# A change to a kernel

A Trainium2 kernel in Tile. Each change is traced through the code before it is run; then its result is given, and at the end why.

## The inputs

From the reference program:

~~~python
D_MODEL = 2048
BATCH = 1
SEQ = 256
DEPTH = 2
MIX_WIDTH = D_MODEL
HEAD_DIM = 128
Q_BLOCK = 128
SB_WIDTH = MIX_WIDTH // 2
SB_HEADS = SB_WIDTH // HEAD_DIM
SC_WIDTH = MIX_WIDTH - SB_WIDTH
SC_GROUPS = SC_WIDTH // HEAD_DIM
CONV_WIDTH = 3
CHUNK = 128
SG_WIDTH = MIX_WIDTH // 2
SG_GROUP_DIM = 128
SG_GROUPS = SG_WIDTH // SG_GROUP_DIM
FOX_WIDTH = MIX_WIDTH - SG_WIDTH
FOX_HEADS = FOX_WIDTH // HEAD_DIM
IN_AB = 3 * SB_WIDTH + 3 * SC_WIDTH
IN_CD = 2 * SG_WIDTH + 3 * FOX_WIDTH + FOX_HEADS
D_FF = 5632
EPS = 1e-6
kernel_name = "hybrid_stickbreak_shortconv_chunkgmlp_fox_block"
_drawn_inputs = setup_inputs
def setup_inputs(seed: int = 0) -> dict:
    key = jax.random.key(seed)
    ks = iter(jax.random.split(key, 32))
    f32 = jnp.float32
    def w(shape, fan_in):
        return jax.random.normal(next(ks), shape, f32) * (fan_in ** -0.5)
    def gain(n):
        return 1.0 + 0.02 * jax.random.normal(next(ks), (n,), f32)
    inp = {}
    inp["x"] = jax.random.normal(next(ks), (BATCH, SEQ, D_MODEL), f32)
    inp["l0_mix_norm_g"] = gain(D_MODEL)
    inp["l0_w_in"] = w((D_MODEL, IN_AB), D_MODEL)
    inp["l0_sc_conv_w"] = w((CONV_WIDTH, SC_WIDTH), CONV_WIDTH)
    inp["l0_w_out"] = w((MIX_WIDTH, D_MODEL), MIX_WIDTH)
    inp["l0_ffn_norm_g"] = gain(D_MODEL)
    inp["l0_ffn_up"] = w((D_MODEL, 2 * D_FF), D_MODEL)
    inp["l0_ffn_conv_w"] = w((CONV_WIDTH, 2 * D_FF), CONV_WIDTH)
    inp["l0_ffn_down"] = w((D_FF, D_MODEL), D_FF)
    inp["l1_mix_norm_g"] = gain(D_MODEL)
    inp["l1_w_in"] = w((D_MODEL, IN_CD), D_MODEL)
    inp["l1_fox_b_f"] = 1.0 + 0.5 * jax.random.normal(next(ks), (FOX_HEADS,), f32)
    inp["l1_sg_w"] = w((SG_GROUPS, CHUNK, CHUNK), CHUNK)
    inp["l1_sg_b"] = 1.0 + 0.1 * jax.random.normal(next(ks), (SG_GROUPS, CHUNK), f32)
    inp["l1_sg_norm_g"] = gain(SG_WIDTH)
    inp["l1_w_out"] = w((MIX_WIDTH, D_MODEL), MIX_WIDTH)
    inp["l1_ffn_norm_g"] = gain(D_MODEL)
    inp["l1_ffn_up"] = w((D_MODEL, 2 * D_FF), D_MODEL)
    inp["l1_ffn_conv_w"] = w((CONV_WIDTH, 2 * D_FF), CONV_WIDTH)
    inp["l1_ffn_down"] = w((D_FF, D_MODEL), D_FF)
    inp["final_norm_g"] = gain(D_MODEL)
    return inp
def setup_inputs(seed=0):
    import zlib
    import numpy as np
    out = dict(_drawn_inputs(seed))
    spreads = {}
    factors = {'l0_ffn_norm_g': 4.036,
     'l1_mix_norm_g': 4.796,
     'l1_sg_norm_g': 72.167,
     'l1_ffn_norm_g': 23.494,
     'final_norm_g': 23.655,
     'l1_sg_b': 2.948,
     'l1_fox_b_f': 2.993}
    for name, (base, spread) in spreads.items():
        noise = np.random.default_rng([zlib.crc32(name.encode()), seed]).standard_normal(out[name].shape)
        drawn = base * np.exp(spread * noise) if base else spread * noise
        out[name] = __import__('jax').numpy.asarray(drawn.astype(out[name].dtype))
    for name, factor in factors.items():
        out[name] = (out[name] * factor).astype(out[name].dtype)
    return out
~~~

## The kernel

This version passes the check below.

~~~python
import math
from collections import deque
from contextlib import ExitStack
import concourse.bass as bass
import concourse.tile as tile
from concourse import mybir
from concourse._compat import with_exitstack
F32 = mybir.dt.float32
F32R = mybir.dt.float32r
BF16 = mybir.dt.bfloat16
AF = mybir.ActivationFunctionType
ALU = mybir.AluOpType
AX = mybir.AxisListType
P = 128
T = 256
D = 2048
KD = D // P
DFF = 5632
HD = 128
NEG = -3.0e38
EPS = 1e-6
QSCALE = HD ** -0.5
GELU_C = math.sqrt(2.0 / math.pi)
RAW_BUFS = 5
HI_BUFS = 4
LO_BUFS = 4
ACT_BUFS = 18
T1_BUFS = 20
T2_BUFS = 4
MM_BUFS = 5
AT_BUFS = 3
HP = 400
START = [("x", 0), ("w", 0), ("x", 1), ("w", 1), ("x", 2), ("w", 2), ("x", 3), ("w", 3)]
@with_exitstack
def trunk(
    ctx: ExitStack,
    tc: tile.TileContext,
    x,
    l0_mix_norm_g,
    l0_w_in,
    l0_sc_conv_w,
    l0_w_out,
    l0_ffn_norm_g,
    l0_ffn_up,
    l0_ffn_conv_w,
    l0_ffn_down,
    l1_mix_norm_g,
    l1_w_in,
    l1_fox_b_f,
    l1_sg_w,
    l1_sg_b,
    l1_sg_norm_g,
    l1_w_out,
    l1_ffn_norm_g,
    l1_ffn_up,
    l1_ffn_conv_w,
    l1_ffn_down,
    final_norm_g,
    out,
):
    nc = tc.nc
    cp = ctx.enter_context(tc.tile_pool(name="cp", bufs=1))
    rawp = ctx.enter_context(tc.tile_pool(name="rawp", bufs=RAW_BUFS))
    hip = ctx.enter_context(tc.tile_pool(name="hip", bufs=HI_BUFS))
    lop = ctx.enter_context(tc.tile_pool(name="lop", bufs=LO_BUFS))
    actp = ctx.enter_context(tc.tile_pool(name="actp", bufs=ACT_BUFS))
    t1p = ctx.enter_context(tc.tile_pool(name="t1p", bufs=T1_BUFS))
    t2p = ctx.enter_context(tc.tile_pool(name="t2p", bufs=T2_BUFS))
    smp = ctx.enter_context(tc.tile_pool(name="smp", bufs=8))
    mmp = ctx.enter_context(tc.tile_pool(name="mmp", bufs=MM_BUFS, space=bass.MemoryType.PSUM))
    atp = ctx.enter_context(tc.tile_pool(name="atp", bufs=AT_BUFS, space=bass.MemoryType.PSUM))
    uid = [0]
    def nm(s):
        uid[0] += 1
        return f"{s}_{uid[0]}"
    def t1(s="t"):
        return t1p.tile([P, T], F32, tag="t1", name=nm(s))
    def t2(s="u"):
        return t2p.tile([P, 768], F32, tag="t2", name=nm(s))
    def at(s="at"):
        return atp.tile([P, 512], F32, tag="at", name=nm(s))
    def small(w=1):
        return smp.tile([P, 8], F32, tag="sm", name=nm("sm"))[:, :w]
    ident = cp.tile([P, P], F32, name="ident")
    nc.gpsimd.memset(ident, 1.0)
    nc.gpsimd.affine_select(out=ident, in_=ident, pattern=[[-1, P]], compare_op=ALU.is_equal,
                            fill=0.0, base=0, channel_multiplier=1)
    ones = cp.tile([P, P], F32, name="ones")
    nc.gpsimd.memset(ones, 1.0)
    nc.scalar.activation(small(2), ones[:, :2], AF.Sqrt)
    nones = cp.tile([P, P], F32, name="nones")
    nc.gpsimd.memset(nones, -1.0)
    ntri = cp.tile([P, P], F32, name="ntri")
    nc.gpsimd.affine_select(out=ntri, in_=nones, pattern=[[-1, P]], compare_op=ALU.is_ge,
                            fill=0.0, base=0, channel_multiplier=1)
    ntri_r = cp.tile([P, P], F32R, name="ntri_r")
    nc.vector.tensor_copy(ntri_r, ntri)
    nones_r = cp.tile([P, P], F32R, name="nones_r")
    nc.vector.tensor_copy(nones_r, nones)
    idb = cp.tile([P, P], BF16, name="idb")
    nc.vector.tensor_copy(idb, ident)
    m01 = cp.tile([P, P], F32, name="m01")
    nc.gpsimd.affine_select(out=m01, in_=ones, pattern=[[1, P]], compare_op=ALU.is_gt,
                            fill=0.0, base=0, channel_multiplier=-1)
    zb = cp.tile([P, P], BF16, name="zb")
    nc.gpsimd.memset(zb, 0.0)
    sb_neg = cp.tile([P, P], BF16, name="sb_neg")
    nc.gpsimd.affine_select(out=sb_neg, in_=zb, pattern=[[1, P]], compare_op=ALU.is_gt,
                            fill=NEG, base=0, channel_multiplier=-1)
    fx_neg = cp.tile([P, P], BF16, name="fx_neg")
    nc.gpsimd.affine_select(out=fx_neg, in_=zb, pattern=[[-1, P]], compare_op=ALU.is_ge,
                            fill=NEG, base=0, channel_multiplier=1)
    g0row = cp.tile([KD, P], F32, name="g0row")
    nc.scalar.dma_start(g0row, l0_mix_norm_g.rearrange("(r p) -> r p", p=P))
    NV = 4 * KD + 8 + 24
    vrow = cp.tile([NV, P], F32, name="vrow")
    g0 = cp.tile([P, KD], F32, name="g0")
    vec = cp.tile([P, NV], F32, name="vec")
    def gcol(i, kt):
        if i == 0:
            return g0[:, kt:kt + 1]
        return vec[:, (i - 1) * KD + kt:(i - 1) * KD + kt + 1]
    def sgn(g):
        return vec[:, 4 * KD + g:4 * KD + g + 1]
    def scw(k, g):
        c = 4 * KD + 8 + k * 8 + g
        return vec[:, c:c + 1]
    waiting, active, limit = deque(), [], [1]
    def tick():
        while waiting and len(active) < limit[0]:
            active.append(waiting.popleft())
        for t in list(active):
            if next(t, 0) == 0:
                active.remove(t)
    def drain():
        while waiting or active:
            tick()
    def rsqrt_of(dst, ss, scale, mk):
        v = mk()
        nc.vector.tensor_scalar(out=v, in0=ss, scalar1=scale[0], scalar2=scale[1], op0=ALU.mult, op1=ALU.add)
        s = mk()
        nc.scalar.activation(s, v, AF.Sqrt)
        r = mk()
        nc.vector.reciprocal(r, s)
        nc.vector.tensor_mul(s, r, r)
        nc.vector.tensor_mul(s, s, v)
        nc.vector.tensor_scalar(out=s, in0=s, scalar1=-0.5, scalar2=1.5, op0=ALU.mult, op1=ALU.add)
        nc.vector.tensor_mul(dst, r, s)
    res = [cp.tile([P, T], F32, tag=f"res{k}", name=f"res{k}") for k in range(KD)]
    sq = cp.tile([P, T], F32, name="sq")
    rstd = cp.tile([P, T], F32, name="rstd")
    rtok = cp.tile([P, 2], F32, name="rtok")
    xg = [None] * KD
    def square(kt):
        sqt = sq if kt == 0 else t1("sqt")
        nc.scalar.activation(sqt, res[kt], AF.Square)
        if kt:
            nc.vector.tensor_add(sq, sq, sqt)
    def make_xg(src, kt, i):
        xg[kt] = cp.tile([P, 2, T], F32R, tag=f"xg{kt}", name=nm("xg"))
        nc.scalar.activation(xg[kt][:, 0, :], src, AF.Copy, scale=gcol(i, kt))
        nc.vector.scalar_tensor_tensor(out=xg[kt][:, 1, :], in0=src, scalar=gcol(i, kt),
                                       in1=xg[kt][:, 0, :].bitcast(F32), op0=ALU.mult, op1=ALU.subtract)
    def norm_task(delay, tokens):
        for _ in range(delay):
            yield 1
        ps = at("ss")
        nc.tensor.matmul(ps[:, :T], lhsT=ones, rhs=sq, start=True, stop=True)
        rsqrt_of(rstd, ps[:, :T], (1.0 / D, EPS), lambda: t1("rs"))
        if tokens:
            for b in range(2):
                d = t1("dg")[:, :P]
                nc.vector.scalar_tensor_tensor(out=d, in0=rstd[:, b * P:(b + 1) * P], scalar=1.0, in1=ident,
                                               op0=ALU.mult, op1=ALU.mult, accum_out=rtok[:, b:b + 1])
    def load(w, r0, col0, halves=False):
        raw = rawp.tile([P, 4, 512], F32, tag="raw", name=nm("raw"))
        src = w[r0:r0 + 512, col0:col0 + 512].rearrange("(k p) n -> p k n", p=P)
        if halves:
            step = 1 if halves == 2 else 2
            for k in range(0, 4, step):
                nc.sync.dma_start(raw[:, k:k + step], src[:, k:k + step])
        else:
            nc.sync.dma_start(raw, src)
        return raw
    def split(rawv, shape=(2, 512), parts=1):
        hi = hip.tile([P, *shape], F32R, tag="hi", name=nm("hi"))
        lo = lop.tile([P, *shape], F32R, tag="lo", name=nm("lo"))
        step = shape[0] // parts
        for i in range(0, shape[0], step):
            c = slice(i, i + step)
            nc.scalar.copy(hi[:, c], rawv[:, c])
            nc.vector.tensor_tensor(out=lo[:, c], in0=rawv[:, c], in1=hi[:, c].bitcast(F32), op=ALU.subtract)
        return hi, lo
    def mm2(ps, hi, lo, a, start, stop):
        nc.tensor.matmul(ps, lhsT=hi, rhs=a.rearrange("p s t -> p (s t)"), start=start, stop=False)
        nc.tensor.matmul(ps[:, :T], lhsT=lo, rhs=a[:, 0, :], start=False, stop=stop)
    def new_ps():
        return mmp.tile([P, 512], F32, tag="mm", name=nm("mm"))
    early = []
    def gemm(w, row0, col0, acts, order=None, pre=None):
        nj = len(acts) // 4
        order = order or list(range(nj))
        pss = [new_ps() for _ in range(4)]
        for j in order:
            if pre and j == 0:
                pre(0)
            by_row = pre is not None and j < 3
            raw = early[j] if pre else load(w, row0 + j * 512, col0)
            for h in range(2):
                if by_row:
                    hi, lo = split(raw[:, 2 * h:2 * h + 2, :], parts=2 if j == 0 else 1)
                    ns, ks = range(4), range(2)
                else:
                    hi, lo = split(raw[:, :, h * 256:(h + 1) * 256], (4, 256))
                    ns, ks = range(2), range(4)
                for n in ns:
                    for k in ks:
                        m, kt = (n, j * 4 + 2 * h + k) if by_row else (2 * h + n, j * 4 + k)
                        mm2(pss[m], hi[:, k, n * P:(n + 1) * P], lo[:, k, n * P:(n + 1) * P],
                            acts[kt], kt == order[0] * 4, kt == order[-1] * 4 + 3)
                tick()
                if pre and h == 0 and j < 3:
                    pre(j + 1)
        return pss
    def gemm_tok(w, col0):
        pss = [new_ps() for _ in range(2)]
        for j in range(4):
            raw = load(w, j * 512, col0)
            for h in range(2):
                hi, lo = split(raw[:, 2 * h:2 * h + 2, :])
                for k in range(2):
                    kt = j * 4 + h * 2 + k
                    for b in range(2):
                        ah = xg[kt][:, 0, b * P:(b + 1) * P]
                        al = xg[kt][:, 1, b * P:(b + 1) * P]
                        nc.tensor.matmul(pss[b], lhsT=ah, rhs=hi[:, k, :], start=(kt == 0), stop=False)
                        nc.tensor.matmul(pss[b], lhsT=ah, rhs=lo[:, k, :], start=False, stop=False)
                        nc.tensor.matmul(pss[b], lhsT=al, rhs=hi[:, k, :], start=False, stop=(kt == KD - 1))
                tick()
        outs = []
        for b in range(2):
            y = actp.tile([P, 512], F32, tag="act", name=nm("vt"))
            nc.scalar.activation(y, pss[b], AF.Copy, scale=rtok[:, b:b + 1])
            outs.append(y)
        return outs
    def split_act(src):
        a = actp.tile([P, 2, T], F32R, tag="act", name=nm("act"))
        nc.scalar.copy(a[:, 0, :], src)
        nc.vector.tensor_tensor(out=a[:, 1, :], in0=src, in1=a[:, 0, :].bitcast(F32), op=ALU.subtract)
        return a
    def evac(ps, scale=None):
        y = t1("y")
        with tc.high_priority(offset=HP):
            nc.scalar.copy(y, ps[:, T:])
            nc.vector.tensor_tensor(out=y, in0=ps[:, :T], in1=y, op=ALU.add)
        if scale is None:
            nc.vector.tensor_mul(y, y, rstd)
        else:
            nc.vector.scalar_tensor_tensor(out=y, in0=y, scalar=scale, in1=rstd, op0=ALU.mult, op1=ALU.mult)
        return y
    def proj(w, col0, scale=None, pre=None):
        return [evac(ps, scale) for ps in gemm(w, 0, col0, xg, pre=pre)]
    def conv3(y, wc):
        a = t1("cv")
        nc.scalar.activation(a, y, AF.Copy, scale=wc(2))
        nc.vector.scalar_tensor_tensor(out=a[:, 1:], in0=y[:, :T - 1], scalar=wc(1), in1=a[:, 1:],
                                       op0=ALU.mult, op1=ALU.add)
        nc.vector.scalar_tensor_tensor(out=a[:, 2:], in0=y[:, :T - 2], scalar=wc(0), in1=a[:, 2:],
                                       op0=ALU.mult, op1=ALU.add)
        return a
    def add_res(w, row0, acts, done=None, order=None):
        for g in range(4):
            pss = gemm(w, row0, g * 512, acts, order)
            for n, ps in enumerate(pss):
                kt = g * 4 + n
                with tc.high_priority(offset=HP):
                    nc.vector.tensor_add(res[kt], ps[:, :T], res[kt])
                    nc.vector.tensor_add(res[kt], ps[:, T:], res[kt])
                if done:
                    done(kt)
    def to_norm(i):
        def done(kt):
            make_xg(res[kt], kt, i)
            square(kt)
        return done
    def attend(pA, pB, v, h):
        po = at("po")
        nc.tensor.matmul(po[:, :T], lhsT=v[0][:, h * P:(h + 1) * P], rhs=pA, start=True, stop=False)
        nc.tensor.matmul(po[:, P:T], lhsT=v[1][:, h * P:(h + 1) * P], rhs=pB, start=False, stop=True)
        a = actp.tile([P, 2, T], F32R, tag="act", name=nm("act"))
        nc.scalar.copy(a[:, 0, :], po[:, :T])
        nc.vector.tensor_tensor(out=a[:, 1, :], in0=po[:, :T], in1=a[:, 0, :].bitcast(F32), op=ALU.subtract)
        return a
    mm = nc.tensor.matmul
    def stick(dst, idx, qs, ks, v, h0):
        zA, zB = at("zA"), at("zB")
        A = zA.rearrange("p (h t) -> p h t", h=2)
        B = zB[:, :T].rearrange("p (h t) -> p h t", h=2)
        zB = zB[:, :T]
        flags = dict(skip_group_check=True)
        for i in range(2):
            mm(A[:, i, :], lhsT=ks[h0 + i][:, :P], rhs=qs[h0 + i], start=(i == 0), stop=True, **flags)
            mm(B[:, i, :], lhsT=ks[h0 + i][:, P:T], rhs=qs[h0 + i][:, P:T], start=(i == 0), stop=True, **flags)
        e, sp = t2("e"), t2("sp")
        mask = m01.unsqueeze(1).to_broadcast([P, 2, P])
        for z, c in ((zA, slice(0, 512)), (zB, slice(512, 768))):
            nc.scalar.activation(e[:, c], z, AF.Abs)
            nc.scalar.activation(e[:, c], e[:, c], AF.Exp, scale=-1.0)
            nc.scalar.activation(e[:, c], e[:, c], AF.Ln, bias=ones[:, 0:1])
            nc.vector.scalar_tensor_tensor(out=sp[:, c], in0=z, scalar=0.0, in1=e[:, c], op0=ALU.max, op1=ALU.add)
        spA = sp[:, :512].rearrange("p (h t) -> p h t", h=2)
        spB = sp[:, 512:].rearrange("p (h t) -> p h t", h=2)
        nc.vector.tensor_mul(spA[:, :, :P], spA[:, :, :P], mask)
        nc.vector.tensor_mul(spB, spB, mask)
        parts = []
        for c in (slice(0, 512), slice(512, 768)):
            hi = actp.tile([P, 512], F32R, tag="act", name=nm("sh"))[:, :c.stop - c.start]
            lo = actp.tile([P, 512], F32R, tag="act", name=nm("sl"))[:, :c.stop - c.start]
            nc.scalar.copy(hi, sp[:, c])
            nc.vector.tensor_tensor(out=lo, in0=sp[:, c], in1=hi.bitcast(F32), op=ALU.subtract)
            parts.append((hi, lo))
        yield 1
        yield 1
        yield 1
        yield 1
        for x_ in parts[0]:
            mm(zA, lhsT=ntri_r, rhs=x_, start=False, stop=False, **flags)
        for x_ in parts[1]:
            mm(A[:, :, P:], lhsT=nones_r, rhs=x_, start=False, stop=False, **flags)
            mm(zB, lhsT=ntri_r, rhs=x_, start=False, stop=False, **flags)
        for i in range(2):
            mm(A[:, i, :P], lhsT=idb, rhs=sb_neg, start=False, stop=True, **flags)
            mm(B[:, i, :], lhsT=idb, rhs=sb_neg, start=False, stop=True, **flags)
        nc.scalar.activation(e[:, :512], zA, AF.Exp)
        nc.scalar.activation(e[:, 512:], zB, AF.Exp)
        yield 1
        yield 1
        for i in range(2):
            dst[idx + i] = attend(e[:, i * T:(i + 1) * T], e[:, 512 + i * P:512 + (i + 1) * P], v, h0 + i)
            yield 1
    xr = x.rearrange("(b p) d -> p b d", p=P)
    xcs = [[], [], [], []]
    for what, j in START:
        if what == "w":
            early.append(load(l0_w_in, j * 512, 0, 2 if j == 0 else j < 3))
            continue
        for b in range(2):
            t = actp.tile([P, 512], F32, tag="act", name=nm("xin"))
            nc.sync.dma_start(t, xr[:, b, j * 512:(j + 1) * 512])
            xcs[j].append(t)
    def bring_x(j):
        xc = xcs[j]
        if j == 0:
            pv = at("pv")
            nc.tensor.transpose(pv[:, :KD], g0row, ident[:KD, :KD])
            nc.vector.tensor_copy(g0, pv[:, :KD])
        for k in range(4):
            kt = j * 4 + k
            px = at("px")
            for b in range(2):
                nc.tensor.transpose(px[:, b * P:(b + 1) * P], xc[b][:, k * P:(k + 1) * P], ident)
            make_xg(px[:, :T], kt, 0)
            if k % 2:
                nc.scalar.copy(res[kt], px[:, :T])
            else:
                nc.vector.tensor_copy(res[kt], px[:, :T])
        token_squares(j, xc)
        if j == 3:
            active.append(first_norm())
    sst = cp.tile([P, 2, 4], F32, name="sst")
    def token_squares(j, xc):
        for b in range(2):
            junk = actp.tile([P, 512], F32, tag="act", name=nm("junk"))
            nc.scalar.activation(junk, xc[b], AF.Square, accum_out=sst[:, b, j:j + 1])
    def first_norm():
        yield 1
        ss = small(2)
        nc.vector.tensor_reduce(out=ss, in_=sst, axis=AX.X, op=ALU.add)
        rsqrt_of(rtok, ss, (1.0 / D, EPS), lambda: small(2))
        yield 1
        ps = at("ss")
        for b in range(2):
            d = t1("dg")[:, :P]
            nc.vector.tensor_scalar(out=d, in0=ident, scalar1=rtok[:, b:b + 1], scalar2=None, op0=ALU.mult)
            nc.tensor.matmul(ps[:, b * P:(b + 1) * P], lhsT=ones, rhs=d, start=(b == 0), stop=True,
                             skip_group_check=True)
        nc.scalar.copy(rstd, ps[:, :T])
        yield 1
    def vectors():
        for i, g in enumerate([l0_ffn_norm_g, l1_mix_norm_g, l1_ffn_norm_g, final_norm_g]):
            nc.scalar.dma_start(vrow[i * KD:(i + 1) * KD, :], g.rearrange("(r p) -> r p", p=P))
        nc.scalar.dma_start(vrow[4 * KD:4 * KD + 8, :], l1_sg_norm_g.rearrange("(r p) -> r p", p=P))
        nc.scalar.dma_start(vrow[4 * KD + 8:NV, :], l0_sc_conv_w.rearrange("k (r p) -> (k r) p", p=P))
        yield 1
        yield 1
        yield 1
        pv = at("pv")
        nc.tensor.transpose(pv[:, :NV], vrow, ident[:NV, :NV])
        nc.vector.tensor_copy(vec, pv[:, :NV])
    mix = [None] * KD
    for g in range(2):
        qs = proj(l0_w_in, g * 512, QSCALE, pre=bring_x if g == 0 else None)
        if g == 0:
            waiting.append(vectors())
        ks = proj(l0_w_in, 1024 + g * 512)
        v = gemm_tok(l0_w_in, 2048 + g * 512)
        if g == 0:
            nc.scalar.activation(small(2), rstd[:, :2], AF.Ln)
        for h in (0, 2):
            waiting.append(stick(mix, g * 4 + h, qs, ks, v, h))
    for g in range(2):
        gc = proj(l0_w_in, 4096 + g * 512)
        hin = proj(l0_w_in, 5120 + g * 512)
        cvs = []
        for n in range(4):
            nc.vector.tensor_mul(hin[n], hin[n], gc[n])
            cvs.append(conv3(hin[n], lambda k: scw(k, g * 4 + n)))
        gb = proj(l0_w_in, 3072 + g * 512)
        for n in range(4):
            nc.vector.tensor_mul(cvs[n], cvs[n], gb[n])
            mix[8 + g * 4 + n] = split_act(cvs[n])
    drain()
    add_res(l0_w_out, 0, mix, to_norm(1))
    active.append(norm_task(3, False))
    NF = DFF // P
    def conv_weights(cw, conv_w):
        rows = []
        for k in range(3):
            row = t1p.tile([P, T], F32, tag="t1", name=nm("cwr"))[:2 * NF, :P]
            nc.scalar.dma_start(row, conv_w[k].rearrange("(r p) -> r p", p=P))
            rows.append(row)
        yield 1
        yield 1
        for k in range(3):
            pt = at("cwt")
            nc.tensor.transpose(pt[:, :2 * NF], rows[k], ident[:2 * NF, :2 * NF])
            nc.scalar.copy(cw[:, k, :], pt[:, :2 * NF])
    def ffn(w_up, conv_w, w_down, done, before=lambda: None):
        cw = cp.tile([P, 3, 2 * NF], F32, tag="cw", name=nm("cw"))
        active.append(conv_weights(cw, conv_w))
        mid = {}
        def up(gi):
            sg = []
            for n, y in enumerate(proj(w_up, gi * 512)):
                c = gi * 4 + n
                a = conv3(y, lambda k: cw[:, k, c:c + 1])
                nc.scalar.activation(a, a, AF.Silu)
                sg.append(a)
            for n, y in enumerate(proj(w_up, DFF + gi * 512)):
                c = gi * 4 + n
                a = conv3(y, lambda k: cw[:, k, NF + c:NF + c + 1])
                nc.vector.tensor_mul(a, a, sg[n])
                mid[c] = split_act(a)
        chunks = [[0, 1], [2, 3], [4, 5], [6, 7], [8, 9, 10]]
        def down(ci):
            ch = chunks[ci]
            k0 = ch[0] * 4
            add_res(w_down, k0 * P, [mid[k0 + i] for i in range(4 * len(ch))],
                    done if ci == len(chunks) - 1 else None)
        for ci, ch in enumerate(chunks):
            for i, gi in enumerate(ch):
                up(gi)
                if ci > 0 and i == 1:
                    if ci == len(chunks) - 1:
                        before()
                    down(ci - 1)
        down(len(chunks) - 1)
    wT = cp.tile([P, 8, P], F32, name="wT")
    sgb = cp.tile([P, 8, P], F32, name="sgb")
    fb = cp.tile([8, 1], F32, name="fb")
    late = {}
    limit[0] = 2
    def bring_gates():
        fraw = rawp.tile([P, 4, 512], F32, tag="raw", name="fraw")
        fr = fraw.rearrange("p a (b c) -> p (a b) c", c=P)
        nc.vector.tensor_scalar(out=fr, in0=rstd[:, :P].unsqueeze(1).to_broadcast([P, KD, P]), scalar1=0.0,
                                scalar2=None, op0=ALU.mult)
        nc.scalar.dma_start(fr[:, :, :8], l1_w_in[:, 5120:5128].rearrange("(k p) n -> p k n", p=P))
        nc.scalar.dma_start(fb, l1_fox_b_f.rearrange("(p o) -> p o", o=1))
        late["fr"] = fr
    ffn(l0_ffn_up, l0_ffn_conv_w, l0_ffn_down, to_norm(2), bring_gates)
    active.append(norm_task(3, True))
    def gate_weights():
        sgw = rawp.tile([P, 4, 512], F32, tag="raw", name="sgw")
        sgr = sgw.rearrange("p a b -> p (a b)")
        nc.vector.tensor_copy(sgr[:, :8], rstd[:, :8])
        nc.scalar.dma_start(sgr[:, :1024].rearrange("p (g s) -> p g s", g=8), l1_sg_w.rearrange("g t s -> t g s"))
        nc.scalar.dma_start(sgb, bass.AP(tensor=l1_sg_b.tensor, offset=l1_sg_b.offset,
                                         ap=[[0, P], [P, 8], [1, P]]))
        yield 1
        yield 1
        for g4 in range(2):
            pt = at("wt")
            for g in range(4):
                nc.tensor.transpose(pt[:, g * P:(g + 1) * P], sgr[:, (g4 * 4 + g) * P:(g4 * 4 + g + 1) * P], ident)
            w4 = wT[:, g4 * 4:g4 * 4 + 4, :]
            nc.scalar.copy(w4, pt.rearrange("p (g t) -> p g t", g=4))
            nc.gpsimd.affine_select(out=w4, in_=w4, pattern=[[0, 4], [1, P]], compare_op=ALU.is_ge,
                                    fill=0.0, base=0, channel_multiplier=-1)
            yield 1
    Lc = cp.tile([P, T], F32R, name="Lc")
    Rc = cp.tile([P, T], F32R, name="Rc")
    hsel = cp.tile([P, 8], F32, name="hsel")
    def forget():
        fr = late["fr"]
        for _ in range(8):
            yield 1
        pf = at("pf")
        for j in range(2):
            hl = hip.tile([P, 8, P], F32R, tag="hi", name=nm("fw"))
            fj = fr[:, j * 8:(j + 1) * 8, :]
            nc.scalar.copy(hl, fj)
            nc.vector.tensor_tensor(out=hl[:, :, 32:40], in0=fj[:, :, :8], in1=hl[:, :, :8].bitcast(F32),
                                    op=ALU.subtract)
            for k in range(8):
                kt = j * 8 + k
                nc.tensor.matmul(pf, lhsT=hl[:, k, :], rhs=xg[kt].rearrange("p s t -> p (s t)"),
                                 start=(kt == 0), stop=(kt == KD - 1))
            yield 1
        ft = t1("ft")[:8, :]
        nc.scalar.copy(ft, pf[32:40, :T])
        nc.vector.tensor_tensor(out=ft, in0=pf[:8, T:], in1=ft, op=ALU.add)
        nc.vector.tensor_tensor(out=ft, in0=pf[:8, :T], in1=ft, op=ALU.add)
        nc.vector.tensor_tensor(out=ft, in0=ft, in1=rstd[:8, :], op=ALU.mult)
        nc.vector.tensor_scalar(out=ft, in0=ft, scalar1=fb, scalar2=None, op0=ALU.add)
        fe = t1("fe")[:8, :]
        nc.scalar.activation(small(2), rstd[:, :2], AF.Ln)
        nc.scalar.activation(fe, ft, AF.Abs)
        nc.scalar.activation(fe, fe, AF.Exp, scale=-1.0)
        nc.scalar.activation(fe, fe, AF.Ln, bias=ones[:8, 0:1])
        nc.vector.scalar_tensor_tensor(out=ft, in0=ft, scalar=0.0, in1=fe, op0=ALU.min, op1=ALU.subtract)
        nc.gpsimd.memset(fe, 0.0)
        cT = t1("cT")[:8, :]
        nc.vector.tensor_tensor_scan(out=cT, data0=ft, data1=fe, initial=0.0, op0=ALU.add, op1=ALU.add)
        nc.gpsimd.memset(Lc.bitcast(F32), 1.0)
        nc.gpsimd.memset(Rc.bitcast(F32), 1.0)
        nc.scalar.copy(Lc[0:8, :], cT)
        ch = Lc[0:8, :].bitcast(F32)
        nc.vector.tensor_tensor(out=Lc[32:40, :], in0=cT, in1=ch, op=ALU.subtract)
        nc.scalar.activation(Rc[64:72, :], cT, AF.Copy, scale=-1.0)
        nc.vector.tensor_tensor(out=Rc[96:104, :], in0=ch, in1=cT, op=ALU.subtract)
        nc.vector.tensor_add(hsel, ident[:, 0:8], ident[:, 32:40])
        nc.vector.tensor_add(hsel, hsel, ident[:, 64:72])
        nc.vector.tensor_add(hsel, hsel, ident[:, 96:104])
    def fox(dst, idx, hh, qT, kT, v, h):
        L = t1p.tile([P, T], F32R, tag="t1", name=nm("L"))
        nc.scalar.activation(L, Lc.bitcast(F32), AF.Copy, scale=hsel[:, hh:hh + 1])
        yield 1
        s = at("s")
        A, B = s[:, 0:T], s[:, T:384]
        mm(A, lhsT=qT[:, P:T], rhs=kT, start=True, stop=False, skip_group_check=True)
        mm(B, lhsT=qT[:, :P], rhs=kT[:, :P], start=False, stop=False, skip_group_check=True)
        mm(A, lhsT=L[:, P:T], rhs=Rc, start=False, stop=False, skip_group_check=True)
        mm(B, lhsT=L[:, :P], rhs=Rc[:, :P], start=False, stop=False, skip_group_check=True)
        mm(A[:, P:T], lhsT=idb, rhs=fx_neg, start=False, stop=True, skip_group_check=True)
        mm(B, lhsT=idb, rhs=fx_neg, start=False, stop=True, skip_group_check=True)
        m = small(2)
        nc.vector.tensor_reduce(out=m[:, 0:1], in_=A, axis=AX.X, op=ALU.max)
        nc.vector.tensor_reduce(out=m[:, 1:2], in_=B, axis=AX.X, op=ALU.max)
        nm_ = small(2)
        nc.vector.tensor_scalar(out=nm_, in0=m, scalar1=-1.0, scalar2=None, op0=ALU.mult)
        p = t2("p")[:, :384]
        rs = small(2)
        nc.scalar.activation(p[:, :T], A, AF.Exp, bias=nm_[:, 0:1], accum_out=rs[:, 0:1])
        nc.scalar.activation(p[:, T:384], B, AF.Exp, bias=nm_[:, 1:2], accum_out=rs[:, 1:2])
        ri = small(2)
        nc.vector.reciprocal(ri, rs)
        nc.vector.tensor_scalar(out=p[:, :T], in0=p[:, :T], scalar1=ri[:, 0:1], scalar2=None, op0=ALU.mult)
        nc.vector.tensor_scalar(out=p[:, T:384], in0=p[:, T:384], scalar1=ri[:, 1:2], scalar2=None, op0=ALU.mult)
        yield 1
        yield 1
        yield 1
        pt = at("ptr")
        nc.tensor.transpose(pt[:, :P], p[:, T:384], ident)
        nc.tensor.transpose(pt[:, P:T], p[:, :P], ident)
        nc.tensor.transpose(pt[:, T:384], p[:, P:T], ident)
        pT = t2("pT")[:, :384]
        nc.vector.tensor_copy(pT, pt[:, :384])
        yield 1
        dst[idx] = attend(pT[:, :T], pT[:, T:384], v, h)
    def gelu2(y, a):
        nc.scalar.activation(a, y, AF.Square)
        nc.vector.tensor_scalar(out=a, in0=a, scalar1=0.044715, scalar2=1.0, op0=ALU.mult, op1=ALU.add)
        nc.vector.tensor_mul(a, a, y)
        nc.scalar.activation(a, a, AF.Tanh, scale=GELU_C)
        nc.vector.scalar_tensor_tensor(out=a, in0=a, scalar=1.0, in1=y, op0=ALU.add, op1=ALU.mult)
    mix = [None] * KD
    active.append(gate_weights())
    active.append(forget())
    vtok = {}
    mv = cp.tile([P, 2, 2], F32, name="mv")
    lr = cp.tile([P, 2], F32, name="lr")
    st = cp.tile([P, 2, 2, 6], F32, name="st")
    def vnorm():
        for b in range(2):
            nc.vector.bn_aggr(out=mv[:, b, :], in_=st[:, b])
        rsqrt_of(lr, mv[:, :, 1], (1.0, 4.0 * EPS), lambda: small(2))
        for b in range(2):
            for g in range(2):
                nc.vector.tensor_scalar(out=vtok[b, g], in0=vtok[b, g], scalar1=mv[:, b, 0:1],
                                        scalar2=lr[:, b:b + 1], op0=ALU.subtract, op1=ALU.mult)
    for g in range(2):
        qs = proj(l1_w_in, 2048 + g * 512, QSCALE)
        ks = proj(l1_w_in, 3072 + g * 512)
        v = gemm_tok(l1_w_in, 4096 + g * 512)
        for h in range(4):
            waiting.append(fox(mix, 8 + g * 4 + h, g * 4 + h, qs[h], ks[h], v, h))
    for g in range(2):
        vs = gemm_tok(l1_w_in, 1024 + g * 512)
        for b in range(2):
            o = actp.tile([P, 512], F32, tag="act", name=nm("gv"))
            vtok[b, g] = o
            gelu2(vs[b], o)
            nc.vector.bn_stats(out=st[:, b, g, :], in_=o)
    vnorm()
    for g in range(2):
        us = proj(l1_w_in, g * 512)
        for n in range(4):
            c = g * 4 + n
            gu = t1("gu")
            gelu2(us[n], gu)
            def mixer(c=c, gu=gu):
                pm = at("pm")
                for b in range(2):
                    nc.tensor.matmul(pm[:, b * P:(b + 1) * P], lhsT=vtok[b, c // 4][:, c % 4 * P:(c % 4 + 1) * P], rhs=wT[:, c, :],
                                     start=(b == 0), stop=True, skip_group_check=True)
                y = t1("cy")
                for b in range(2):
                    nc.vector.scalar_tensor_tensor(out=y[:, b * P:(b + 1) * P], in0=pm[:, b * P:(b + 1) * P],
                                                   scalar=sgn(c), in1=sgb[:, c, :], op0=ALU.mult, op1=ALU.add)
                nc.vector.scalar_tensor_tensor(out=y, in0=y, scalar=0.5, in1=gu, op0=ALU.mult, op1=ALU.mult)
                return split_act(y)
            mix[c] = mixer()
    drain()
    add_res(l1_w_out, 0, mix, to_norm(3), [2, 3, 0, 1])
    active.append(norm_task(3, False))
    outs = {}
    def final(kt):
        if kt == 8:
            nc.scalar.activation(small(2), sq[:, :2], AF.Sqrt)
        square(kt)
        c, n = divmod(kt, 4)
        if n == 0:
            for b in range(2):
                outs[c, b] = at("fo")
        y = t1("fy")
        nc.scalar.activation(y, res[kt], AF.Copy, scale=gcol(4, kt))
        for b in range(2):
            nc.tensor.transpose(outs[c, b][:, n * P:(n + 1) * P], y[:, b * P:(b + 1) * P], ident)
        if n == 3 and c < 3:
            for b in range(2):
                o = actp.tile([P, 512], F32, tag="act", name=nm("o"))
                nc.scalar.copy(o, outs[c, b])
                outs[c, b] = o
    ffn(l1_ffn_up, l1_ffn_conv_w, l1_ffn_down, final)
    pr = at("pr")
    for b in range(2):
        nc.tensor.matmul(pr[:, b:b + 1], lhsT=sq[:, b * P:(b + 1) * P], rhs=ones[:, 0:1],
                         start=(b == 0), stop=True, skip_group_check=True)
    rt = small(2)
    rsqrt_of(rt, pr[:, :2], (1.0 / D, EPS), lambda: small(2))
    outr = out.rearrange("(b p) d -> p b d", p=P)
    for c in range(4):
        for b in range(2):
            o = outs[c, b]
            d = o if c < 3 else actp.tile([P, 512], F32, tag="act", name=nm("o"))
            if b == 0:
                nc.vector.tensor_scalar(out=d, in0=o, scalar1=rt[:, b:b + 1], scalar2=None, op0=ALU.mult)
            else:
                nc.scalar.activation(d, o, AF.Copy, scale=rt[:, b:b + 1])
            (nc.sync if b == 0 else nc.scalar).dma_start(outr[:, b, c * 512:(c + 1) * 512], d)
_INS = [
    "x", "l0_mix_norm_g", "l0_w_in", "l0_sc_conv_w", "l0_w_out", "l0_ffn_norm_g", "l0_ffn_up",
    "l0_ffn_conv_w", "l0_ffn_down", "l1_mix_norm_g", "l1_w_in", "l1_fox_b_f", "l1_sg_w", "l1_sg_b",
    "l1_sg_norm_g", "l1_w_out", "l1_ffn_norm_g", "l1_ffn_up", "l1_ffn_conv_w", "l1_ffn_down",
    "final_norm_g",
]
def kernel(**inputs):
    import numpy as _np
    import concourse.bacc as _bacc
    from concourse.bass_utils import run_bass_kernel_spmd as _run
    nc = _bacc.Bacc("TRN2", target_bir_lowering=False, num_devices=1)
    arrays, args = {}, []
    for name in _INS:
        a = _np.ascontiguousarray(inputs[name])
        if name == "x":
            a = a.reshape(T, D)
        arrays[f"in_{name}_dram"] = a
        args.append(nc.dram_tensor(f"in_{name}_dram", a.shape, mybir.dt.from_np(a.dtype), kind="ExternalInput").ap())
    args.append(nc.dram_tensor("out_0_dram", (T, D), F32, kind="ExternalOutput").ap())
    with tile.TileContext(nc, schedule_with_timeline_sim=True) as tc:
        trunk(tc, *args)
    r = _run(nc, [arrays], core_ids=[0])
    return r.results[0]["out_0_dram"].reshape(1, T, D)
~~~

## The check

Each version is built for the chip and then run in the instruction-level simulator with its race detector on. The run must end, and the outputs must be finite and agree with the reference within bounds. A version can fail by a data race, a semaphore race, a deadlock, NaN or inf, wrong values, a read of memory that it has not written, or a refusal by the build. The simulator fills memory that was never written with NaN and refuses most reads of bytes that still belong to an earlier tile. Tile gives a tile its slot at its first write; tiles of one tag take their slots in the order in which the code first writes them, while other ready work may be reordered; a deadlock over slots is found when the kernel is built. The race detector takes semaphore waits and drains, with what follows from them, as order. Queue order serves between TensorE's matmuls and transposes, except in the row-tile case below; on another engine it does not order a compute instruction's write after an earlier compute instruction's read, whatever the distance. It also counts as data races, when nothing orders them, two engines on one PSUM bank and 32-partition quadrant, reads included; two matmuls from different row tiles of one tiling mode into one bank and quadrant; and two Pool instructions in which different Q7 cores both read or both write the same 16 partitions, the cores being counted from each operand's start partition. A wait on an engine's compute instruction covers its earlier compute instructions. Most reads of SBUF or PSUM bytes last written under another tensor's name are refused, padding included.

## Change 1, to the kernel above

~~~diff
--- before.py
+++ after.py
@@ -635,10 +635,14 @@
     add_res(l1_w_out, 0, mix, to_norm(3), [2, 3, 0, 1])
     active.append(norm_task(3, False))
     outs = {}
+    sq_last = t1("sql")
     def final(kt):
         if kt == 8:
             nc.scalar.activation(small(2), sq[:, :2], AF.Sqrt)
-        square(kt)
+        if kt < KD - 1:
+            square(kt)
+        else:
+            nc.scalar.activation(sq_last, res[kt], AF.Square)
         c, n = divmod(kt, 4)
         if n == 0:
             for b in range(2):
@@ -654,9 +658,10 @@
                 outs[c, b] = o
     ffn(l1_ffn_up, l1_ffn_conv_w, l1_ffn_down, final)
     pr = at("pr")
-    for b in range(2):
-        nc.tensor.matmul(pr[:, b:b + 1], lhsT=sq[:, b * P:(b + 1) * P], rhs=ones[:, 0:1],
-                         start=(b == 0), stop=True, skip_group_check=True)
+    for i, part in enumerate((sq, sq_last)):
+        for b in range(2):
+            nc.tensor.matmul(pr[:, b:b + 1], lhsT=part[:, b * P:(b + 1) * P], rhs=ones[:, 0:1],
+                             start=(i == 0 and b == 0), stop=(i == 1), skip_group_check=True)
     rt = small(2)
     rsqrt_of(rt, pr[:, :2], (1.0 / D, EPS), lambda: small(2))
     outr = out.rearrange("(b p) d -> p b d", p=P)
~~~

### Trace

1. The diff, hunk by hunk.
- Hunk 1a: `sq_last = t1("sql")`, a new [128, 256] fp32 tile in pool `t1p`, tag "t1", 20 slots of 1 KiB per partition. It is created before the second `ffn` call.
- Hunk 1b: in `final`, `square(kt)` runs for kt 0..14. For kt 15 a ScalarE Square writes `sq_last` from `res[15]`. The `sqt` tile and the `tensor_add(sq, sq, sqt)` of kt 15 are gone.
- Hunk 2: two matmuls into `pr` (tag "at", one PSUM bank) become four, over `sq` and then `sq_last`. `start` is set on the first only, `stop` on the last two.

2. Does the early `t1("sql")` call hold a slot through the whole FFN, or block the tag? Tile gives the slot at the first write, and the first write of `sq_last` is `nc.scalar.activation(sq_last, res[kt], AF.Square)` at kt 15. `final` is the `done` of the last `down` only (`done if ci == len(chunks) - 1 else None`), so this write comes after every `up`. In the order of first writes it stands where the old `sqt` of kt 15 stood, between `fy` of kt 14 and `fy` of kt 15. The FFN sees the same 20 slots as before.

3. How long does `sq_last` live, and can that starve the tag? It lives from kt 15 until the matmuls with i = 1. The "t1" tiles written after it are counted here:
- `y = t1("fy")` at kt 15, read by two transposes.
- The last `rsqrt_of` uses `small(2)`, tag "sm", and the output loop uses tag "act".

Only one later tile needs a slot. At that point the live "t1" tiles are at most a few `sqt` and `fy` tiles from kt 12..14, whose readers do not depend on `sq_last`. No cycle forms over this tag.

4. Slots of tag "at", 3 banks. At c = 3, n = 0 (kt 12), `outs[3,0]` and `outs[3,1]` are created; their first writes are the transposes of kt 12. For c = 3 they are not copied out in `final` (`if n == 3 and c < 3`), so they stay until the output loop. `pr` takes the third slot once the `outs[2,b]` tiles are released by `nc.scalar.copy(o, outs[c, b])` at kt 11. The count is 3 of 3, and the diff adds no "at" tile. `pr` is a live tile of its own and so has its own bank.

5. Who writes `sq` and `sq_last` before the reads?
- kt 0: `sqt = sq`, and the Square overwrites all of `sq`.
- kt 7: Square into a new `sqt`, then `tensor_add(sq, sq, sqt)`.
- kt 14: the last add, so `sq` holds the sum over kt 0..14.
- kt 15: `kt < KD - 1` is 15 < 15, false, so `sq_last` gets `res[15]` squared on all 128 × 256 elements.

`add_res` runs g 0..3 and n 0..3 and calls `done(kt)` after both `tensor_add(res[kt], ...)` lines, so kt 15 is reached and `res[15]` is final. The read at kt 8, `sq[:, :2]` through Sqrt, sees a non-negative partial sum and is untouched. Both tiles are fully written before the matmul loop.

6. The four matmuls, with the written-bits of the bank. Each has lhsT [128, 128] fp32, rhs `ones[:, 0:1]` [128, 1] and output [128, 1], covering all four quadrants. The Trainium skill, "PSUM — Partial Sum Buffer", states that a starting matmul clears the bits of the whole bank on its quadrants, and that a matmul without the flag adds where the bit is set and overwrites where it is clear.
- i 0, b 0: start is true. The bits of the bank are cleared, column 0 gets the partition sums of `sq[:, 0:128]`, and its bit is set.
- i 0, b 1: start is false and the bit of column 1 is clear. It overwrites with the sums of `sq[:, 128:256]` and sets the bit.
- i 1, b 0: the bit of column 0 is still set, since no second start came. It adds the sums of `sq_last[:, 0:128]`.
- i 1, b 1: it adds the sums of `sq_last[:, 128:256]` onto column 1.

The same page warns that two open groups in one bank and quadrant cannot both start, and that the groups must use disjoint columns. Here one start is issued and the columns are 0 and 1, which is the idiom it names as working.

7. Can a start elsewhere clear these bits in between, or can the four run out of order? Other starting matmuls and the transposes go to `mmp` banks or to `outs[3,b]`, which are different live tiles in different banks. The matmul (0, 1) writes other bytes than (0, 0), so the question is whether it could be placed first and then lose its bit. Both read `sq` after the same last add and become ready together. Tile's bank tracking gives two TensorE instructions on one tensor queue order. The Trainium skill, "TensorE: Matmul & The Clock Gate", says matmuls start and end in program order. All four use K = 128 from partition 0, so no row tiles are involved. The order is the written one.

8. The flags. The first two matmuls now have `stop=False` and the groups interleave. `skip_group_check=True` is on every one of the four, and each column's last matmul carries `stop=True`. The operands are legal: `sq_last` is fp32 SBUF like `sq`, and ScalarE reads and writes SBUF.

9. Order across engines. `sq_last` is written by ScalarE and read by TensorE, a tracked read after write. The removed add took two dependencies with it: VectorE waiting on the ScalarE Square of kt 15, and the matmuls waiting on that add. The matmuls now depend on the add of kt 14 and on the Square of kt 15 directly. The neighbours of the new Square on ScalarE are `fy` of kt 14 and `fy` of kt 15; the latter only reads `res[15]` as well. The i = 0 matmuls may run early, and the VectorE read `pr[:, :2]` in `rsqrt_of` overlaps both columns and so depends on all four writers.

10. Values. Column b holds, per token, the sum over partitions of squares for kt 0..14 plus that for kt 15, which is all 2048 features. Only the order of fp32 additions differs, and the `1.0 / D` scale still fits. SBUF and PSUM totals are unchanged, as no pool or tag grew.

11. Weighing. No fault was followed to a failure. The early tile creation is harmless because the slot comes with the write at kt 15. The riskiest new access is the accumulation onto `pr[:, b:b + 1]` by two interleaved groups in one bank, closed by `start=(i == 0 and b == 0)` together with `skip_group_check=True`. The remaining doubt is the slot handling of the early-created tile at build time. The version is expected to pass.

Verdict before the run: it passes the check (chance of passing: 90 in 100).

### Result

The version passed the check.

## Why change 1 passed

A near version was refused by the build:

~~~text
ValueError: Not enough space for pool "t2p" with 12 kb per partition, max_allocated=0 in MemoryType.SB. There was 11.59375 kb per partition left
  Pool allocated at kernel.py:68
  line 697, in kernel: trunk(tc, *args)
~~~

From that version to this one:

~~~diff
--- before.py
+++ after.py
@@ -636,5 +636,5 @@
     active.append(norm_task(3, False))
     outs = {}
-    sq_last = cp.tile([P, T], F32, name="sq_last")
+    sq_last = t1("sql")
     def final(kt):
         if kt == 8:
~~~

The change needs a second buffer, for the squares of kt 15, in a kernel whose SBUF is nearly full. The near version took it from `cp`, where a newly named tile that shares no existing tag adds its own space: `[P, T]` fp32 is 256 × 4 = 1024 bytes per partition. `t2p` needs 4 × 768 × 4 = 12288 bytes. The message leaves it 11.59375 kb, which is 11872 bytes, or 416 short. Without the extra tile 12896 bytes remain, 608 more than `t2p` takes.

The rule, from the message and the code: a new tile in `cp` that shares no existing tag enlarges the pool, while `sq_last = t1("sql")` shares the 20 slots of tag "t1" and adds nothing. The slot is taken at the first write, the Square of kt 15, so the early call holds none during the FFN. One "t1" tile, the last `fy`, is written after it.

The other risk is the two interleaved sums in the bank of `pr`. The Trainium skill, "PSUM — Partial Sum Buffer", allows groups that are open at once only one starting matmul per bank and quadrant, the first issued, with disjoint columns. `start=(i == 0 and b == 0)` on columns 0 and 1 meets that. A second start was not run, and the pass shows nothing about a chip.

The trace in hindsight. The forecast was right. Steps 2, 6 and 10 decided it: the slot comes at the write of kt 15, one start serves both columns, and "no pool or tag grew". Step 10 closed the space question in one line, without seeing that only 608 bytes remain after `t2p`, less than one such tile. Step 7 rested on the builder keeping the four matmuls in written order, step 8 on what `skip_group_check=True` permits, and step 3 on a guess at which "t1" tiles are live. The pass shows that none of these, nor the early-created tile doubted in step 11, led to a fault in this build and simulator run; it does not show which "t1" tiles were live.

To carry over. When a change adds an SBUF tile to a kernel with large pools, check whether it shares an existing tag's slots or is a newly named tile that enlarges its pool; here one 1024-byte tile exceeded the margin. For a shared tag, count the slot's life from the first write.
